# A change to a kernel

A Trainium2 kernel in raw Bass. Each change is traced through the code before it is run; then its result is given, and at the end why.

## The inputs

From the reference program:

~~~python
D_MODEL = 1024
BATCH = 1
SEQ = 512
DEPTH = 2
RET_HEADS = 4
RET_DK = 128
RET_DV = 128
FOX_HEADS = 8
FOX_DH = 64
D_FF = 2816
CHUNK = 128
Q_BLOCK = 128
ROPE_BASE = 10000.0
EPS = 1e-6
RET_QK = RET_HEADS * RET_DK
RET_V = RET_HEADS * RET_DV
FOX_W = FOX_HEADS * FOX_DH
IN_SPLITS = (RET_QK, RET_QK, RET_V, RET_V, FOX_W, FOX_W, FOX_W, FOX_HEADS, D_MODEL, D_MODEL)
IN_COLS = sum(IN_SPLITS)
BLOCK = 128
NORM_EPS = 1e-6
SWA_WINDOW = 128
SWA_HEADS = 4
SWA_KV_HEADS = 2
SWA_HEAD_DIM = 64
CONV_WIDTH = 256
CONV_K = 3
MLA_HEADS = 4
MLA_Q_RANK = 256
MLA_KV_RANK = 128
MLA_NOPE_DIM = 64
MLA_ROPE_DIM = 32
MLA_V_DIM = 64
ROPE_THETA = 10000.0
SB_HEADS = 4
SB_HEAD_DIM = 64
GROUP_WIDTH = 256
N_GROUPS = 4
D_MIX = GROUP_WIDTH * N_GROUPS
A_Q = SWA_HEADS * SWA_HEAD_DIM
A_KV = SWA_KV_HEADS * SWA_HEAD_DIM
SB_W = SB_HEADS * SB_HEAD_DIM
D_IN = int(sum(IN_SIZES))
SPLIT_IDX = [int(v) for v in np.cumsum(IN_SIZES)[:-1]]
_drawn_inputs = setup_inputs
def setup_inputs(seed=0):
    out = dict(first_inputs(seed))
    for name, value in second_inputs(seed + 1).items():
        if name != "x":
            out[name + "_2"] = value
    return out
def setup_inputs(seed=0):
    import zlib
    import numpy as np
    out = dict(_drawn_inputs(seed))
    spreads = {}
    factors = {'ret_norm': 3.362,
     'norm_ffn2': 2.733,
     'attn_sinks_2': 8.0,
     'conv_b_2': 8.0,
     'mla_q_norm_2': 5.922,
     'mla_kv_norm_2': 3.596}
    for name, (base, spread) in spreads.items():
        noise = np.random.default_rng([zlib.crc32(name.encode()), seed]).standard_normal(out[name].shape)
        drawn = base * np.exp(spread * noise) if base else spread * noise
        out[name] = __import__('jax').numpy.asarray(drawn.astype(out[name].dtype))
    for name, factor in factors.items():
        out[name] = (out[name] * factor).astype(out[name].dtype)
    return out
~~~

## The kernel

This version passes the check below. Parts that the changes do not touch are left out, as marked.

~~~python
from contextlib import ExitStack
import numpy as np
import concourse.bass as bass
import concourse.mybir as mybir
F32 = mybir.dt.float32
F32R = mybir.dt.float32r
I32 = mybir.dt.int32
BF16 = mybir.dt.bfloat16
ALU = mybir.AluOpType
ACT = mybir.ActivationFunctionType
AX_X = mybir.AxisListType.X
P = 128
D, S, DEPTH, F = 1024, 512, 2, 2816
KD = D // P
TT = S // P
KF = F // P
RH, RDK = 4, 128
# ... lines 18 to 22 left out
MH, M_NOPE, M_ROPE, M_V, QR, KVR = 4, 64, 32, 64, 256, 128
# ... lines 24 to 30 left out
TM_COLS = KR_AT + KR_W
EPS = 1e-6
NEG = -1e31
UNITS = 8
# ... lines 35 to 41 stand in the diff
PLAINS = (6, 4, 4, 4)
SEVENS = tuple(KF - n for n in PLAINS)
PLAIN_AT = tuple(sum(PLAINS[:f]) for f in range(2 * DEPTH))
SEVEN_AT = tuple(sum(SEVENS[:f]) for f in range(2 * DEPTH))
# ... lines 46 to 67 left out
BT_CONV = BT_DK + 2
BT_GATE = BT_CONV + 6
BT_WOUT = BT_GATE + KD
LAYER2 = BT_WOUT + KD
SECOND = DEPTH * LAYER1
# ... lines 73 to 89 left out
class At:
    def __init__(self, four, more):
        self.four, self.more = four, more
    def __add__(self, panels):
        return At(self.four, self.more + panels)
    def fours(self, count):
        return At(self.four + count, self.more)
    @property
    def slot(self):
        return self.more % SLOTS
    def done(self, panels=1):
        return self.four * SLOTS + (self.more + panels)
    @property
    def raw(self):
        return self.more % RAW_SLOTS
    def landed(self):
        return (self.four * (SLOTS // RAW_SLOTS) + (self.more // RAW_SLOTS + 1)) * 16
class Steps:
    def __init__(self, sem, *names, started=0):
        self.sem, self.names, self.n, self.started = sem, names, len(names), started
    def at(self, round_, name):
        return self.sem, round_ * self.n + (self.names.index(name) + 1 + self.started)
    def before(self, round_):
        return self.sem, round_ * self.n + self.started
def build(nc, stream, x_in, vec, const, mask, decay, rope, ff_w, pos, rows, out):
    ctx = ExitStack()
    with ctx:
# ... lines 117 to 120 left out
        def sem(name):
            return ctx.enter_context(nc.semaphore(name))
        psum = ctx.enter_context(nc.psum_tensor("bank", [P, 8 * S], F32))
        bank = [psum[:, i * S:(i + 1) * S] for i in range(8)]
# ... lines 125 to 136 left out
        rstd = sb("rstd", [P, S])
        stds = sb("stds", [P, 2 * TT])
        std_col, std2 = stds[:, 0:TT], stds[:, TT:2 * TT]
        cols = sb("cols", [P, 2 * TT])
        rstd_col, r1_col = cols[:, 0:TT], cols[:, TT:2 * TT]
        raw = sb("raw", [P, RAW_SLOTS, PANEL])
        gap("wl", 192)
        wl = sb("wl", [P, SLOTS, PANEL], F32R)
        wh = sb("wh", [P, SLOTS, PANEL], F32R)
# ... lines 146 to 331 left out
        g_post = sb("g_post", [P, D], F32, out_mem)
        g_next = sb("g_next", [P, D], F32, out_mem)
        hn = sb("hn", [P, 2, D], F32, out_mem)
# ... lines 335 to 338 left out
        zrest, zstd, zinv, xsum, xstd, xinv = (sb(name, [P, TT], F32, out_mem)
                                               for name in ("zrest", "zstd", "zinv", "xsum", "xstd", "xinv"))
        gap("ygh", 352, out_mem)
        ygh = sb("ygh", [P, KD, S], F32R, out_mem)
        ygl = sb("ygl", [P, KD, S], F32R, out_mem)
        out_mem.close()
        hyb.close()
# ... lines 346 to 363 stand in the diff
        fin_sq = Steps(sem("final_squares_act"), "SQ")
        fin_acc = Steps(sem("final_squares_dve"), "ACC")
        fin_sd = Steps(sem("final_act"), "S2")
        fin_r = Steps(sem("final_dve"), "R1", "A", "B", "R2")
        fin_x = Steps(sem("final_x_dve"), "X")
        chain_col_pe = Steps(sem("chain_col_pe"), "COL")
        chain_bc_pe = Steps(sem("chain_bc_pe"), "BC")
        chain_sd = Steps(sem("chain_act"), "SD")
        chain = Steps(sem("chain_dve"), "RC", "H", "L", "DH", "DG", "RB")
# ... lines 373 to 383 left out
        gated = Steps(sem("gate_act"), "S")
# ... lines 385 to 388 left out
        ffs = Steps(sem("forget_dve"), "H", "L", "Z", "ZB", "LF", "C", "CH", "CL0", "CL1")
# ... lines 390 to 393 left out
        ret_sc, ret_pv, ret_tr = (Steps(sem(f"ret_{k}_pe"), "P") for k in ("scores", "values", "turned"))
        ret = Steps(sem("ret_dve"), "Q", "QC", "QS", "QR", "K", "KC", "KS", "KR", "G0", "P0", "P1", "P2", "P3", "G1")
        ret_end = Steps(ret.sem, "Q", "QC", "QS", "QR", "K", "KC", "KS", "KR", "P0", "P1", "P2", "P3", "G0", "G1")
        ret_n = Steps(sem("ret_norm_dve"), "RC", "N0", "N1", "N2", "N3")
        ret_y = Steps(sem("ret_out_dve"), "Y", "YL")
        ret_sw = Steps(sem("ret_swap_act"), "Q0", "Q1", "K0", "K1")
        ret_sq = Steps(sem("ret_norm_act"), "S0", "S1", "S2", "S3", "SD")
        ret_h = Steps(sem("ret_out_act"), "YH")
        fx_set = sem("fox_set_dve")
        fx_s = [Steps(sem(f"fox_scores_{e}_pe"), "P") for e in "ab"]
        fx_v = Steps(sem("fox_values_pe"), "P")
        fx_t = [Steps(sem(f"fox_turned_{e}_pe"), "T0", "T1", "T2") for e in "ab"]
        fx_q = Steps(sem("fox_qk_dve"), "Q", "K")
# ... lines 407 to 412 left out
        fx_x = [Steps(sem(f"fox_exp_{e}_act"), "X1", "X0") for e in "ab"]
# ... lines 414 to 423 left out
        mla = Steps(sem("mla_q_dve"), "Z", "KC", "KM", "KR", *[f"{w}{h}" for h in range(MH) for w in "CSR"])
# ... lines 425 to 429 left out
        conv = Steps(sem("conv_dve"), "C", "X", "U", "A", "B", "D", "G", "Y")
        mla_sc = Steps(sem("mla_scores_pe"), "SC")
        mla_mx = Steps(sem("mla_max_dve"), "M", "N")
        mla_ex = Steps(sem("mla_exp_act"), "X")
# ... lines 434 to 445 left out
        swa_ex = Steps(sem("swa_exp_act"), "X", "K")
# ... lines 447 to 450 left out
        swa_dve = Steps(sem("swa_values_dve"), "E", "Q", "R")
        swa_ev = Steps(sem("swa_turned_probs_act"), "E0")
        sb_sc = Steps(sem("stick_scores_pe"), "Z")
# ... lines 454 to 473 left out
        out_sq = Steps(sem("out_squares_act"), "H", "Q0", "Q1", "Q2", "Q3")
        out_sd = Steps(sem("out_std_act"), "SD")
        out_rest = Steps(sem("out_rest_dve"), "B")
        post = Steps(sem("post_dve"), "RC", "Z0", "Z1", "X")
        next_sq = Steps(sem("next_act"), "Q", "SD")
        next_h = Steps(sem("next_dve"), "RC", "H")
# ... lines 480 to 484 left out
        HALVES = (slice(0, FDH), slice(FDH, P))
# ... lines 486 to 489 left out
        KEY_ROWS = slice(64, 64 + KR_W)
# ... lines 491 to 494 left out
        STICK_BANKS = ((2, 3, 4), (1, 5, 0))
        PIECES = ((0, 0, 512), (1, 512, 512), (2, 1024, 256))
        FILL_BANK = (0, 1, 0, 1, 0, 1, 0, 1, 7, 7, 7, 7, 7, 6)
# ... lines 498 to 504 stand in the diff
            rest = KF - KT_MAJOR
            return range(d * rest // UNITS, (d + 1) * rest // UNITS)
        def place(name, q):
            b = 4 * (1 - q)
            at = {"Q4": b * S, "Q3": b * S + HALF, "Q7": (b + 1) * S, "Q5": (b + 1) * S + HALF,
                  "Q2": (b + 2) * S, "Q6": (b + 2) * S + HALF, "Q1": 7 * S + q * HALF}[name]
            return slice(at, at + HALF)
        def two_places(a, b, q):
            a, b = place(a, q).start, place(b, q).start
            return psum[:, a:2 * b - a].rearrange("p (t c) -> p t c", c=b - a)[:, :, 0:HALF]
        def twice(t):
            return t.rearrange("p (t c) -> p t c", t=1).to_broadcast([P, 2, t.shape[1]])
        def block_at(base, name, c):
            s, half = {"A11": (0, 0), "A22": (0, 1), "S3": (1, 0), "S1": (1, 1), "A12": (2, c % 2),
                       "S2": (3, 0), "S4": (3, 1)}[name]
            return (base + s).slot, slice(half * BLOCK, (half + 1) * BLOCK)
# ... lines 521 to 533 left out
                return xh[:, U_FIRST + kt, :], xl[:, U_FIRST + kt, :]
            return urh[:, kt - KT_MAJOR, :], url[:, kt - KT_MAJOR, :]
        def hidden_ahead(kt):
            return [k for k in (kt + U_FIRST, kt + U_FIRST + 2 if kt >= KT_MAJOR - 2 else KF) if k < KF]
# ... lines 538 to 552 stand in the diff
            with sp.Fori(1, N_PANELS // RAW_SLOTS) as g:
                for n in range(RAW_SLOTS):
                    sp.wait_ge(split_lo, g * RAW_SLOTS + (n + 1 - RAW_SLOTS))
                    sp.dma_start(raw[:, n, :], stream[g * RAW_SLOTS + n]).then_inc(raw_in[n], 16)
# ... lines 557 to 565 stand in the diff
        def _(gp):
            starts = [At(l * (LAYER1 // SLOTS), a) for l in range(DEPTH) for a in (0, AT_FFN2)]
            def load(f, c):
                at = starts[f] + 2 * (PLAINS[f] + c)
# ... lines 570 to 574 left out
                gp.dma_start(s31[:, c % 2, :, :], stream[at.done(0)].rearrange("p (a b) -> p a b", b=BLOCK))\
                  .then_inc(sum_load, 16)
            def add(f, c):
                at = starts[f] + 2 * (PLAINS[f] + c) + 1
                gp.wait_ge(sum_load, (SEVEN_AT[f] + c + 1) * 16)
                gp.dma_start(s31[:, c % 2, :, :], twice(stream[at.done(0)][:, 0:BLOCK]), accum_op=ALU.add)\
                  .then_inc(sum_add[c % 2], 16)
            for f in range(2 * DEPTH):
                load(f, 0)
                for c in range(SEVENS[f]):
                    add(f, c)
# ... lines 586 to 588 left out
        def _(pe):
# ... lines 590 to 596 left out
            def panel_ready(at):
                pe.wait_ge(split_lo, at.done())
# ... lines 599 to 617 left out
            def ffn_in(f, n, idx, first_banks):
                late = n == 0
                def pair(j, at, it, first):
                    q = 2 * (j % 2)
                    a, b = (bank[i] for i in (first_banks if first and j == 0 else (q, q + 1)))
                    if first:
                        if j < 2:
                            pe.wait_ge(*resid.at(n * KD + (1 if j == 0 else KD - 1), "X"))
# ... lines 626 to 634 stand in the diff
                                last = mm3(o[:], ((at + half).slot, unit(side * 4 + i)), xh[:, k, :], xl[:, k, :],
                                           k == 0, k == KD - 1)
                        last.then_inc(panel_done, 1)
                        if first and j == late:
                            if half == 1:
                                chain_bc(n, 7)
                            else:
                                if late:
                                    pe.wait_ge(const_in, 16)
                                chain_col(n, 6)
                for j in range(PLAINS[f]):
                    pair(j, idx + 2 * j, PLAIN_AT[f] + j, j < 2 + late)
            def ffn_seven(f, idx):
                base = idx + 2 * PLAINS[f]
                def product(q, name, c, weights, moving):
                    s, cols = block_at(base, weights, c)
# ... lines 651 to 998 left out
            def hybrid(m):
                q0 = At(0, SECOND + m * LAYER2)
# ... lines 1001 to 1201 left out
                for group in ((0,), (1,), (2, 3)) if m < DEPTH - 1 else ((0,), (1,), (2,), (3,)):
                    for j, k in enumerate(READY):
# ... lines 1204 to 1206 left out
                        for t in group:
                            last = by_token(bank[OUT_BANKS[1][t]][:], t, k, ygh, ygl, at, c, j == 0, j == KD - 1)
# ... lines 1209 to 1217 left out
                for t, tiles, turned in ((0, first, None), (1, first, None), (0, rest, 2), (1, rest, None),
                                         (2, first, 3), (2, rest, None), (3, first, None), (3, rest, None)):
                    pe.wait_ge(*next_lo.at(t, "AB"[tiles is rest]))
                    for k in tiles:
                        at = q0 + LAYER2 + k // 2
                        panel_ready(at)
                        c = slice(k % 2 * S, k % 2 * S + TM_COLS)
                        last = by_token(bank[4 + t][:, 0:TM_COLS], t, k, xh, xl, at, c, k == 0, k == KD - 1)
                        if t == TT - 1 and k % 2 == 1:
# ... lines 1227 to 1233 stand in the diff
                p0 = At(l * (LAYER1 // SLOTS), 0)
                ffn_in(l * 2, l * 3, p0, FIRST_BANKS[0])
                ffn_seven(l * 2, p0)
                ffn_out(l * 2, p0 + FFN_IN)
                n = l * 3 + 1
                for t in range(TT):
                    pe.wait_ge(*resid.at(n * KD + t, "X"))
# ... lines 1241 to 1250 left out
                for k in range(KD):
                    c = slice(k * FF_W, k * FF_W + P)
# ... lines 1253 to 1271 left out
        def _(act):
            def high(at, first=False):
                act.wait_ge(raw_in[at.raw], at.landed())
                if not first:
                    act.wait_ge(panel_done, at.done(1 - SLOTS))
                act.activation(wh[:, at.slot, :], raw[:, at.raw, :], ACT.Copy).then_inc(split_hi, 1)
            def squares(n, after=None):
                for d in range(KD):
                    act.wait_ge(*resid.at(n * KD + d, "X"))
# ... lines 1281 to 1292 left out
            def ffn_in(f, idx):
                late = f == 0
# ... lines 1295 to 1297 left out
                def high_a(i, c):
                    at = panel_at(base, i, c)
                    act.wait_ge(raw_in[at.raw], at.landed())
                    act.wait_ge(panel_done, base.done(-3) if i is None and c == 0 else at.done(-1))
                    act.activation(wh[:, base.slot, :], raw[:, at.raw, :], ACT.Copy).then_inc(split_hi, 1)
                def high_a12(i, c):
                    at = panel_at(base, i, c) + 1
                    act.wait_ge(raw_in[at.raw], at.landed())
                    act.wait_ge(panel_done, base.done(-1) if i is None and c < 2 else at.done(-3))
                    s, cols = block_at(base, "A12", c)
                    act.activation(wh[:, s, cols], raw[:, at.raw, BLOCK:PANEL], ACT.Copy).then_inc(split_hi, 1)
                def high_s24(i, c):
                    act.wait_ge(split_lo, panel_at(base, i, c).done(2))
# ... lines 1311 to 1314 left out
                    act.activation(wh[:, (base + 3).slot, :], s24[:].rearrange("p a b -> p (a b)"), ACT.Copy).then_inc(w_hi.sem, 1)
                def high_s31(i, c):
# ... lines 1317 to 1321 left out
                    act.activation(wh[:, (base + 1).slot, :], s31[:, c % 2, :, :].rearrange("p a b -> p (a b)"), ACT.Copy)                       .then_inc(w_hi.sem, 1)
# ... lines 1323 to 1574 left out
            def hybrid(m):
                q0 = At(0, SECOND + m * LAYER2)
                def ahead(tile, tiles=1):
                    for i in range(tile, tile + tiles):
                        if q0.more + i + LEAD < N_PANELS:
                            high(q0 + i + LEAD)
# ... lines 1581 to 1636 left out
                for h in range(MH):
# ... lines 1638 to 1653 left out
                    act.activation(prt[:, h % 2, 6 * P:10 * P], bank[6][:], ACT.Copy).then_inc(mla_ev.sem, 1)
                    act.wait_ge(*mla_pe.at(it, "T2"))
                    act.activation(prt[:, h % 2, P:3 * P], bank[5][:, 0:2 * P], ACT.Copy).then_inc(mla_ev.sem, 1)
# ... lines 1657 to 1669 left out
                for h in range(SWH):
# ... lines 1671 to 1676 left out
                    act.activation(prt[:, h % 2, 4 * P:8 * P], bank[6][:], ACT.Copy).then_inc(swa_ev.sem, 1)
# ... lines 1678 to 1696 left out
                for h in range(BH):
# ... lines 1698 to 1716 left out
                    act.activation(y_sb[:, :, h * BDH:(h + 1) * BDH],
                                   bank[6][:, 0:TT * BDH].rearrange("p (t c) -> p t c", c=BDH),
                                   ACT.Copy).then_inc(sb_act.sem, 1)
# ... lines 1720 to 1725 left out
                def gate_hi(j):
                    act.wait_ge(*gate_y.at(m * KD + j, "Y"))
                    act.activation(ygh[:, READY[j], :], yg[:, j % 2, :], ACT.Copy).then_inc(gate_h.sem, 1)
                for d in range(KD):
                    act.wait_ge(*gate_in.at(m * KD + d, "G"))
                    act.activation(gates[:, d, :], gates[:, d, :], ACT.Silu).then_inc(gate_s.sem, 1)
                    if d == 1:
                        gate_hi(0)
# ... lines 1734 to 1748 stand in the diff
                                          accum_out=zsum[:, 0, t:t + 1])
                last.then_inc(out_sq.sem, 1)
                act.wait_ge(sqrt_set, m + (DEPTH + 1))
                def out_std(t):
                    if t < TT - 1:
                        act.wait_ge(*out_pe.at(m, f"T{t}"))
                    else:
                        act.wait_ge(panel_done, (q0 + BT_WOUT).done(KD))
                    act.activation(gates[:, TT + t, :], bank[OUT_BANKS[1][t]][:], ACT.Square,
                                   accum_out=zsum[:, 1, t:t + 1]).then_inc(out_sq.sem, 1)
                    act.wait_ge(*out_rest.at(m, "B"))
                    act.wait_ge(*out_sq.at(m, f"Q{t}"))
                    act.activation(zstd[:, t:t + 1], zsum[:, 1, t:t + 1], ACT.Sqrt, bias=zrest[:, t:t + 1],
                                   scale=1.0 / D).then_inc(out_sd.sem, 1)
                def next_std(t):
                    act.wait_ge(*post.at(m * TT + t, "X"))
                    squares = slice(t % 2 * 2, t % 2 * 2 + 2)
# ... lines 1766 to 1768 left out
                    act.wait_ge(*next_sq.at(t, "Q"))
                    act.activation(xstd[:, t:t + 1], xsum[:, t:t + 1], ACT.Sqrt, bias=eps[:], scale=1.0 / D)\
                       .then_inc(next_sq.sem, 1)
                def next_high(t):
                    act.wait_ge(*next_tr.at(t, "T"))
                    for c in range(2):
                        act.activation(xh[:, c * (KD // 2):(c + 1) * (KD // 2), t * P:(t + 1) * P],
                                       bank[OUT_BANKS[c][t]][:].rearrange("p (d c) -> p d c", c=P), ACT.Copy)\
# ... lines 1777 to 1786 left out
                ahead(BT_WOUT + 5, 2)
                next_high(1)
                out_std(2)
                out_std(3)
                ahead(BT_WOUT + 7, 2)
                next_std(2)
# ... lines 1793 to 1810 stand in the diff
            high(At(0, 1 + LEAD))
            high(At(0, 2 + LEAD))
            act.wait_ge(const_in, 16)
# ... lines 1814 to 1820 left out
            for l in range(DEPTH):
                p0 = At(l * (LAYER1 // SLOTS), 0)
                ffn_in(l * 2, p0)
                ffn_out(l * 2, l * 3 + 1, p0 + FFN_IN)
                act.wait_ge(*resid.at((l * 3 + 1) * KD + KD - 1, "X"))
# ... lines 1826 to 1858 left out
        def _(dve):
            def low(at):
                dve.wait_ge(split_hi, at.done())
                dve.tensor_tensor(wl[:, at.slot, :], raw[:, at.raw, :], wh[:, at.slot, :].bitcast(F32),
                                  ALU.subtract).then_inc(split_lo, 1)
            def prepare(n, d, g):
                gain = gains2[:, d:d + 1] if n == FINAL else vecs[:, g * KD + d:g * KD + d + 1]
                dve.wait_ge(*resid.at(n * KD + d, "X"))
                dve.tensor_scalar(xh[:, d, :], x[:, d, :], gain, None, ALU.mult).then_inc(prep.sem, 1)
                dve.wait_ge(*prep.at(n * KD + d, "XH"))
                dve.scalar_tensor_tensor(out=xl[:, d, :], in0=x[:, d, :], scalar=gain,
                                         in1=xh[:, d, :].bitcast(F32), op0=ALU.mult,
                                         op1=ALU.subtract).then_inc(prep.sem, 1)
            def add_squares(n, d):
# ... lines 1873 to 1875 left out
                else:
                    dve.wait_ge(*acc.at(n * KD + d - 1, "ACC"))
                    dve.tensor_tensor(ssq[:], ssq[:], (sq, diag)[d % 2][:], ALU.add).then_inc(acc.sem, 1)
# ... lines 1879 to 1900 left out
            def norm_chain(n, b, between=None):
                dve.wait_ge(*chain_sd.at(n, "SD"))
# ... lines 1903 to 1912 left out
            def ffn_in(f, n, idx, first_banks):
                late = n == 0
# ... lines 1915 to 1942 left out
                def sum_2(i, c):
# ... lines 1944 to 1947 left out
                    dve.tensor_tensor(s24[:, 0, :], s31[:, c % 2, 1, :], raw[:, at.raw, 0:BLOCK], ALU.add)                       .then_inc(split_lo, 1)
                def low_a12(i, c):
                    at = panel_at(base, i, c) + 1
                    dve.wait_ge(split_hi, at.done(1))
                    s, cols = block_at(base, "A12", c)
                    dve.tensor_tensor(wl[:, s, cols], raw[:, at.raw, BLOCK:PANEL], wh[:, s, cols].bitcast(F32),
                                      ALU.subtract)
                def sum_4(i, c):
                    at = panel_at(base, i, c) + 1
                    dve.wait_ge(split_lo, at.done(0))
                    dve.tensor_tensor(s24[:, 1, :], s24[:, 0, :], raw[:, at.raw, BLOCK:PANEL], ALU.add)                       .then_inc(split_lo, 1)
                def low_s24(i, c):
                    dve.wait_ge(*w_hi.at(r(i, c), "S24"))
                    dve.tensor_tensor(wl[:, (base + 3).slot, :], s24[:].rearrange("p a b -> p (a b)"), wh[:, (base + 3).slot, :].bitcast(F32),
                                      ALU.subtract).then_inc(w_lo.sem, 1)
                def low_s31(i, c):
                    dve.wait_ge(*w_hi.at(r(i, c), "S31"))
                    dve.tensor_tensor(wl[:, (base + 1).slot, :], s31[:, c % 2, :, :].rearrange("p a b -> p (a b)"),
                                      wh[:, (base + 1).slot, :].bitcast(F32), ALU.subtract).then_inc(w_lo.sem, 1)
                def add_a(i, c):
# ... lines 1968 to 1970 left out
                    dve.tensor_tensor(gate_w2[:, q, 0:3:2, :], two_places("Q2", "Q6", q), twice(first_out[:, q, :]),
                                      ALU.add).then_inc(added.sem, 1)
                def add_b(i, c):
# ... lines 1974 to 1976 left out
                    dve.tensor_tensor(w34[:], two_places("Q7", "Q5", q), twice(gate_w2[:, q, 2, :]), ALU.add)                       .then_inc(added.sem, 1)
                def add_c(i, c):
# ... lines 1979 to 1981 left out
                    dve.tensor_tensor(gate_w2[:, q, 1, :], psum[:, place("Q3", q)], w34[:, 1, :], ALU.add)                       .then_inc(added.sem, 1)
                def add_d(i, c):
                    dve.tensor_tensor(up[:], two_places("Q4", "Q5", c % 2), twice(w34[:, 0, :]), ALU.add)                       .then_inc(added.sem, 1)
                def hidden_tile(i, c):
                    dve.wait_ge(*gated.at(r(i, c), "S"))
# ... lines 1987 to 2011 left out
                if PLAINS[f] == 4:
# ... lines 2013 to 2033 left out
                    low_a(None, 0)
                    sum_2(None, 0)
                    moving_low("T3", XN[0, 1], "HT3")
# ... lines 2037 to 2044 stand in the diff
                    if not late:
                        low(idx + 4)
                        low(idx + 5)
# ... lines 2048 to 2098 left out
            def hidden_low(f, kt):
                dve.wait_ge(*u_hi.at(f * KF + kt, "H"))
                h, l = u_place(kt)
                dve.tensor_tensor(l, hid[:, kt, :], h.bitcast(F32), ALU.subtract).then_inc(u_lo.sem, 1)
            def ffn_out(f, n, idx):
# ... lines 2104 to 2118 left out
                for d in range(KD):
# ... lines 2120 to 2125 left out
                    dve.scalar_tensor_tensor(out=x[:, d, :], in0=bank[(4 + d) % 8][:], scalar=0.5,
                                             in1=x[:, d, :], op0=ALU.mult, op1=ALU.add).then_inc(resid.sem, 1)
# ... lines 2128 to 2133 left out
            def ret_norm(it):
                dve.wait_ge(*ret_sq.at(it, "SD"))
# ... lines 2136 to 2397 left out
            def hybrid(m):
                q0 = At(0, SECOND + m * LAYER2)
                def ahead(tile, tiles=1):
                    for i in range(tile, tile + tiles):
                        if q0.more + i + LEAD < N_PANELS:
                            low(q0 + i + LEAD)
# ... lines 2404 to 2534 left out
                def gate_load(g):
                    dve.wait_ge(panel_done, (q0 + BT_GATE + g).done())
                    normed(gates[:, g, :], bank[FILL_BANK[6 + g]][:], gate_in)
                    if g < KD - 2:
                        ahead(BT_GATE + g)
# ... lines 2540 to 2574 left out
                for h in range(SWH):
# ... lines 2576 to 2588 left out
                    dve.wait_ge(*swa_dve.at(it, "Q"))
                    dve.reciprocal(sinv[:, h, :], ssum[:, h % 2, :]).then_inc(swa_dve.sem, 1)
# ... lines 2591 to 2598 left out
                    if h == SWH - 1:
                        dve.wait_ge(*gn_act.at(m, "Q1"))
                        dve.tensor_tensor(cgs[:], cgs[:], cxs[:], ALU.add).then_inc(gn.sem, 1)
# ... lines 2602 to 2617 left out
                dve.reciprocal(ginv[:, 0:2, :], gstd[:, 0:2, :]).then_inc(gn.sem, 1)
# ... lines 2619 to 2628 left out
                dve.reciprocal(ginv[:, 2:4, :], gstd[:, 2:4, :]).then_inc(gn.sem, 1)
# ... lines 2630 to 2632 left out
                def gated(j):
                    d, it = READY[j], m * KD + j
                    if j >= 2:
                        dve.wait_ge(*gate_l.at(it - 2, "L"))
                    if d // 2 == 1:
                        if d == 2:
                            dve.wait_ge(*gn_pe.at(m, "BC"))
                            for c in range(2):
                                dve.scalar_tensor_tensor(out=y_conv[:, c, :], in0=y_conv[:, c, :],
                                                         scalar=vecs[:, bass.ds(m * KD + (V_GRP + 2 + c), 1)],
                                                         in1=bank[0][:], op0=ALU.mult, op1=ALU.mult)\
                                   .then_inc(gn.sem, 1)
                        dve.wait_ge(*gn.at(m, f"B{d - 2}"))
                        dve.tensor_tensor(yg[:, j % 2, :], y_conv[:, d - 2, :], gates[:, d, :], ALU.mult)\
                           .then_inc(gate_y.sem, 1)
                    else:
                        i = (0, None, 1, 2)[d // 2]
                        dve.wait_ge(*gate_s.at(m * KD + d, "S"))
                        dve.wait_ge(*gn_pe.at(m, f"T{i}"))
                        dve.scalar_tensor_tensor(out=yg[:, j % 2, :], in0=bank[GROUP_BANKS[i][d % 2]][:],
                                                 scalar=vecs[:, bass.ds(m * KD + (V_GRP + d), 1)], in1=gates[:, d, :],
                                                 op0=ALU.mult, op1=ALU.mult).then_inc(gate_y.sem, 1)
                def gated_lo(j):
                    dve.wait_ge(*gate_h.at(m * KD + j, "H"))
                    dve.tensor_tensor(ygl[:, READY[j], :], yg[:, j % 2, :], ygh[:, READY[j], :].bitcast(F32),
# ... lines 2658 to 2678 stand in the diff
                    if m < DEPTH - 1 and t >= 2:
                        dve.wait_ge(*next_tr.at(t - 2, "T"))
                    for c in range(2):
# ... lines 2682 to 2693 stand in the diff
                                      hn[:, t % 2, :].rearrange("p (a s) -> p a s", s=S), ALU.add)\
                       .then_inc(post.sem, 1)
                def next_normed(t):
                    dve.wait_ge(*next_sq.at(t, "SD"))
                    dve.reciprocal(xinv[:, t:t + 1], xstd[:, t:t + 1]).then_inc(next_h.sem, 1)
                    dve.wait_ge(*next_h.at(t, "RC"))
                    dve.scalar_tensor_tensor(out=hn[:, t % 2, :],
# ... lines 2701 to 2703 left out
                def next_low(t):
                    for c in range(2):
                        tiles, tok = slice(c * (KD // 2), (c + 1) * (KD // 2)), slice(t * P, (t + 1) * P)
                        dve.wait_ge(*next_hi.at(t, "AB"[c]))
                        dve.tensor_tensor(xl[:, tiles, tok],
                                          bank[OUT_BANKS[c][t]][:].rearrange("p (d c) -> p d c", c=P),
                                          xh[:, tiles, tok].bitcast(F32), ALU.subtract).then_inc(next_lo.sem, 1)
# ... lines 2711 to 2719 left out
                ahead(BT_WOUT + 5, 2)
                next_low(1)
                residual(2)
                ahead(BT_WOUT + 7, 2)
                next_normed(2)
                residual(3)
                next_low(2)
# ... lines 2727 to 2745 stand in the diff
            for d in range(KD):
                add_squares(0, d)
                if d == 3:
                    low(At(0, LEAD))
            low(At(0, 1 + LEAD))
            low(At(0, 2 + LEAD))
# ... lines 2752 to 2757 left out
            for l in range(DEPTH):
                p0 = At(l * (LAYER1 // SLOTS), 0)
# ... lines 2760 to 2765 left out
                dve.tensor_tensor(ffl[:], ffraw[:], ffh[:].bitcast(F32), ALU.subtract).then_inc(ffs.sem, 1)
# ... lines 2767 to 2777 left out
                dve.tensor_tensor(fz[0:FF_W], bank[4][0:FF_W, :], rstd[0:FF_W, :], ALU.mult).then_inc(ffs.sem, 1)
                dve.wait_ge(*ffs.at(l, "Z"))
                dve.tensor_scalar(fz[0:FF_W], fz[0:FF_W], vecs[0:FF_W, bass.ds(l + V_BF, 1)], None, ALU.add)\
                   .then_inc(ffs.sem, 1)
                for h in range(RH):
# ... lines 2783 to 2786 left out
                    if h == 0:
                        dve.wait_ge(*ffs_act.at(l, "LN"))
                        dve.scalar_tensor_tensor(out=fz[0:FF_W], in0=fz[0:FF_W], scalar=0.0, in1=fa[0:FF_W],
                                                 op0=ALU.min, op1=ALU.subtract).then_inc(ffs.sem, 1)
                        dve.wait_ge(*ffs.at(l, "LF"))
                        dve.tensor_tensor_scan(cum[0:FF_W, :], ones[0:FF_W, 0:1].to_broadcast([FF_W, S]), fz[0:FF_W], 0.0,
                                               ALU.mult, ALU.add).then_inc(ffs.sem, 1)
# ... lines 2794 to 2800 left out
                    elif h == 1:
                        dve.wait_ge(*ffs.at(l, "CL1"))
                        for e, half in enumerate(HALVES[::-1]):
                            dve.memset(qlc[half, e, :].bitcast(F32), -FDH ** 0.5).then_inc(fx_set, 1)
                            dve.memset(kgh[half, e, :].bitcast(F32), 0.0).then_inc(fx_set, 1)
# ... lines 2806 to 2809 left out
                for d in range(KD):
                    dve.wait_ge(panel_done, (p0 + AT_WOUT + d).done())
                    dve.tensor_tensor(x[:, d, :], bank[2 + 3 * (d % 2)][:], x[:, d, :], ALU.add).then_inc(resid.sem, 1)
# ... lines 2813 to 2822 left out
            for d in range(1, KD):
# ... lines 2824 to 2826 left out
                dve.tensor_tensor(x2[:, 0, :], x2[:, 0, :], x2[:, d, :], ALU.add).then_inc(fin_acc.sem, 1)
            def both_norms(between):
                dve.wait_ge(*chain_sd.at(FINAL, "SD"))
                dve.reciprocal(r1_col, std_col).then_inc(fin_r.sem, 1)
# ... lines 2831 to 2835 left out
                dve.reciprocal(std2, std_col).then_inc(fin_r.sem, 1)
# ... lines 2837 to 2846 left out
def table_of_constants():
# ... lines 2848 to 2854 left out
    half = M_ROPE // 2
# ... lines 2856 to 2876 left out
def rope_table():
    half = RDK // 2
# ... lines 2879 to 2893 left out
    both = w_in.reshape(2, KD // 2, P, 2, KF, P).transpose(4, 0, 2, 3, 1, 5)
    both = both.reshape(2 * KF, P, 2, BLOCK)
# ... lines 2896 to 2898 left out
    both = both.reshape(2 * KF, P, PANEL)
# ... lines 2900 to 2903 left out
def first_layer(a, l):
# ... lines 2905 to 2910 left out
    late = ret[-2:].copy()
# ... lines 2912 to 2918 left out
def second_layer(a, l):
# ... lines 2920 to 2923 left out
    half = M_ROPE // 2
# ... lines 2925 to 2939 left out
def kernel(**inputs):
# ... lines 2941 to 2945 left out
    stream = np.concatenate(panels)
# ... lines 2947 to 2982 left out
~~~

## The check

Each version is built for the chip and then run in the instruction-level simulator with its race detector on. The run must end, and the outputs must be finite and agree with the reference within bounds. A version can fail by a data race, a semaphore race, a deadlock, NaN or inf, wrong values, a read of memory that it has not written, or a refusal by the build. The simulator fills memory that was never written with NaN and refuses most reads of bytes that still belong to an earlier tile. The race detector takes semaphore waits and drains, with what follows from them, as order. Queue order serves between TensorE's matmuls and transposes, except in the row-tile case below; on another engine it does not order a compute instruction's write after an earlier compute instruction's read, whatever the distance. It also counts as data races, when nothing orders them, two engines on one PSUM bank and 32-partition quadrant, reads included; two matmuls from different row tiles of one tiling mode into one bank and quadrant; and two Pool instructions in which different Q7 cores both read or both write the same 16 partitions, the cores being counted from each operand's start partition. A wait on an engine's compute instruction covers its earlier compute instructions. Most reads of SBUF or PSUM bytes last written under another tensor's name are refused, padding included.

## Change 1, to the kernel above

~~~diff
--- before.py
+++ after.py
@@ -35,7 +35,7 @@
 PANEL = UNITS * P
 RAW_SLOTS, SLOTS = 2, 4
 LEAD = 3
-X_PARTS = 4
+X_PARTS = (0, 1, 2, 4, 6, KD)
 KT_MAJOR = 16
 HALF = S // 2
 BLOCK = PANEL // 2
@@ -346,18 +346,19 @@
         raw_in = [sem(f"raw_in{i}") for i in range(RAW_SLOTS)]
         split_hi, split_lo = sem("split_hi_act"), sem("split_lo_dve")
         panel_done = sem("panel_done")
-        x_part = [sem(f"x_part{i}") for i in range(X_PARTS)]
+        raw_half = sem("raw_half")
+        x_part = [sem(f"x_part{i}") for i in range(len(X_PARTS) - 1)]
         vec_in, const_in, pos_in = sem("vec_in"), sem("const_in"), sem("pos_in")
         mask_in = sem("mask_in")
         tab_in = sem("tab_in")
         memsets = sem("memsets")
         mask_set = sem("mask_set")
         stored = sem("stored")
-        half_tile = sem("half_tile_dve")
+        tail = Steps(sem("last_tile_dve"), "G0", "G1", "RC", "X0", "X1")
         resid = Steps(sem("residual_dve"), "X")
         prep = Steps(sem("prep_dve"), "XH", "XL")
         acc = Steps(sem("squares_dve"), "ACC")
-        warm_set = sem("warm_set_dve")
+        start_set = Steps(sem("start_dve"), "WARM", "HALF")
         start_h = sem("start_operand_act")
         prep_sq = Steps(sem("prep_act"), "SQ")
         gains_set = sem("both_gains_dve")
@@ -498,7 +499,7 @@
         CONV_TILES = 3 * (CONV_W // P)
         GROUP_BANKS = ((4, 5), (0, 1), (2, 3))
         OUT_BANKS = ((4, 5, 6, 7), (0, 1, 2, 3))
-        X_TURNED = ((0, 1, 2), (3, 4, 5), (6, None, 7))
+        X_TURNED = ((0, 1, None), (2, 3, 4), (5, None, 6), (7, None, None))
         OFF = (0, 512, 896, 1152)
         FIRST_BANKS = ((4, 5), (4, 0))
         def rest_done(d):
@@ -538,15 +539,21 @@
         def u_free(idx, kt):
             before = kt - U_FIRST - U_RING if kt < KT_MAJOR else kt - KT_MAJOR + U_FIRST
             return idx.done(before + 1)
+        def x_tiles(i):
+            return slice(X_PARTS[i], X_PARTS[i + 1])
+        def first_panel(t, part):
+            cols = slice(part * 2 * P, (part + 1) * 2 * P)
+            return t.rearrange("p (s c) -> p s c", c=BLOCK)[:, :, cols]
         block = ctx.enter_context(nc.Block())
         @block.sync
         def _(sp):
-            sp.dma_start(raw[:, 0, :], stream[0]).then_inc(raw_in[0], 16)
+            sp.dma_start(first_panel(raw[:, 0, :], 0), first_panel(stream[0], 0)).then_inc(raw_half, 16)
             sp.dma_start(vecs[:], vec).then_inc(vec_in, 16)
+            sp.dma_start(first_panel(raw[:, 0, :], 1), first_panel(stream[0], 1)).then_inc(raw_in[0], 16)
+            sp.dma_start(x[:, x_tiles(2), :], x_in[:, x_tiles(2), :]).then_inc(x_part[2], 16)
             sp.dma_start(raw[:, 1, :], stream[1]).then_inc(raw_in[1], 16)
-            for i in range(X_PARTS // 2, X_PARTS):
-                d = slice(i * KD // X_PARTS, (i + 1) * KD // X_PARTS)
-                sp.dma_start(x[:, d, :], x_in[:, d, :]).then_inc(x_part[i], 16)
+            for i in (3, 4):
+                sp.dma_start(x[:, x_tiles(i), :], x_in[:, x_tiles(i), :]).then_inc(x_part[i], 16)
             sp.dma_start(cst[:], const).then_inc(const_in, 16)
             sp.dma_start(mask32[:], mask).then_inc(mask_in, 16)
             sp.dma_start(posi[:], pos).then_inc(pos_in, 16)
@@ -557,9 +564,9 @@
             for t in range(TT - 1):
                 sp.wait_ge(*post.at((DEPTH - 1) * TT + t, "X"))
                 sp.dma_start(out[t], x[:, 2 * t:2 * t + 2, :]).then_inc(stored, 16)
-            sp.wait_ge(half_tile, 1)
+            sp.wait_ge(*tail.at(0, "X0"))
             sp.dma_start(out[TT - 1, :, 0], x[:, KD - 2, :]).then_inc(stored, 16)
-            sp.wait_ge(*post.at(DEPTH * TT - 1, "X"))
+            sp.wait_ge(*tail.at(0, "X1"))
             sp.dma_start(out[TT - 1, :, 1], x[:, KD - 1, :]).then_inc(stored, 16)
             sp.wait_ge(stored, 16 * (TT + 1))
         @block.gpsimd
@@ -626,9 +633,15 @@
                     else:
                         pe.wait_ge(*fin.at(it - 2, "B"))
                     for half in range(2):
-                        panel_ready(at + half)
+                        begins = late and j == half == 0
+                        if begins:
+                            pe.wait_ge(*start_set.at(0, "HALF"))
+                        else:
+                            panel_ready(at + half)
                         for i in range(KD // 2):
                             k = half * (KD // 2) + i
+                            if begins and i == 2:
+                                panel_ready(at)
                             if first and j == 0:
                                 x_ready(n, k)
                             for side, o in enumerate((a, b)):
@@ -1227,7 +1240,7 @@
                             last.then_inc(panel_done, 1)
                     if turned:
                         turn_next(turned)
-            pe.wait_ge(warm_set, 1)
+            pe.wait_ge(*start_set.at(0, "WARM"))
             for _ in range(5):
                 pe.matmul(bank[7][:], rstd[:, 0:P], rstd[:], start=True, stop=True)
             for l in range(DEPTH):
@@ -1734,15 +1747,22 @@
                         gate_hi(1)
                     elif d == 5:
                         ahead(BT_GATE + KD - 2)
+                        gate_hi(2)
                     elif d == 6:
+                        gate_hi(3)
                         ahead(BT_GATE + KD - 1)
-                for j in range(2, KD):
-                    gate_hi(j)
+                gate_hi(4)
+                ahead(BT_WOUT)
+                gate_hi(5)
+                gate_hi(6)
+                ahead(BT_WOUT + 1)
+                gate_hi(7)
                 act.activation(root[:], eps[:], ACT.Sqrt).then_inc(sqrt_set, 1)
+                ahead(BT_WOUT + 2)
                 act.dma_start(g_post[:], rows[2 * m]).then_inc(rows_in, 16)
                 if m < DEPTH - 1:
                     act.dma_start(g_next[:], rows[2 * m + 1]).then_inc(rows_in, 16)
-                ahead(BT_WOUT, KD // 2 + 1)
+                ahead(BT_WOUT + 3, 2)
                 act.wait_ge(panel_done, (q0 + BT_WOUT).done(KD // 2))
                 for t in range(TT):
                     last = act.activation(gates[:, t, :], bank[OUT_BANKS[0][t]][:], ACT.Square,
@@ -1793,18 +1813,21 @@
                 next_high(2)
                 next_std(3)
                 next_high(3)
-            for i in range(X_PARTS // 2):
-                d = slice(i * KD // X_PARTS, (i + 1) * KD // X_PARTS)
-                act.dma_start(x[:, d, :], x_in[:, d, :]).then_inc(x_part[i], 16)
+            for i in range(2):
+                act.dma_start(x[:, x_tiles(i), :], x_in[:, x_tiles(i), :]).then_inc(x_part[i], 16)
             act.wait_ge(memsets, 1)
             act.activation(start_a[:], eps[:], ACT.Copy).then_inc(rg_act.sem, 1)
-            high(At(0, 0), True)
+            act.wait_ge(raw_half, 16)
+            act.activation(first_panel(wh[:, 0, :], 0), first_panel(raw[:, 0, :], 0), ACT.Copy).then_inc(start_h, 1)
             act.wait_ge(vec_in, 16)
             for d in range(KD):
-                if d % (KD // X_PARTS) == 0:
-                    act.wait_ge(x_part[d * X_PARTS // KD], 16)
+                if d in X_PARTS:
+                    act.wait_ge(x_part[X_PARTS.index(d)], 16)
                 act.activation(xh[:, d, :], x[:, d, :], ACT.Copy, scale=vecs[:, d:d + 1]).then_inc(start_h, 1)
-                if d == 2:
+                if d == 1:
+                    act.wait_ge(raw_in[0], 16)
+                    act.activation(first_panel(wh[:, 0, :], 1), first_panel(raw[:, 0, :], 1), ACT.Copy).then_inc(split_hi, 1)
+                if d == 3:
                     high(At(0, 1), True)
             high(At(0, 2), True)
             squares(0, lambda d: d == 3 and high(At(0, 3), True))
@@ -2037,8 +2060,8 @@
                     moving_low("T4", XN[1, 0], "HT4")
                     low_a12(None, 0)
                     sum_4(None, 0)
+                    low_s31(None, 0)
                     evicted(3)
-                    low_s31(None, 0)
                     product(3)
                 else:
                     evicted(0)
@@ -2658,21 +2681,45 @@
                                       ALU.subtract).then_inc(gate_l.sem, 1)
                 gated(0)
                 gated(1)
-                for j in range(2, KD):
-                    gated_lo(j - 2)
-                    if j == 2:
-                        gate_load(KD - 1)
-                    gated(j)
-                    if j in (2, 3):
-                        ahead(BT_GATE + KD - 4 + j)
-                gated_lo(KD - 2)
-                gated_lo(KD - 1)
-                ahead(BT_WOUT, KD // 2 + 1)
+                gated_lo(0)
+                gated_lo(1)
+                gate_load(KD - 1)
+                gated(2)
+                gated(3)
+                ahead(BT_GATE + KD - 2)
+                gated_lo(2)
+                gated(4)
+                gated_lo(3)
+                ahead(BT_GATE + KD - 1)
+                gated(5)
+                gated_lo(4)
+                ahead(BT_WOUT)
+                gated(6)
+                gated_lo(5)
+                ahead(BT_WOUT + 1)
+                gated(7)
+                gated_lo(6)
+                gated_lo(7)
+                ahead(BT_WOUT + 2, 3)
                 dve.wait_ge(*out_sq.at(m, "H"))
                 dve.tensor_scalar(zrest[:], zsum[:, 0, :], 1.0 / D, EPS, ALU.mult, ALU.add).then_inc(out_rest.sem, 1)
                 dve.wait_ge(rows_in, (3 if m else 2) * 16)
                 def residual(t):
                     it = m * TT + t
+                    if it == DEPTH * TT - 1:
+                        for c in range(2):
+                            if c:
+                                dve.wait_ge(*out_sq.at(m, f"Q{t}"))
+                            dve.tensor_tensor(hn[:, t % 2, c * S:(c + 1) * S], bank[OUT_BANKS[c][t]][:],
+                                              g_post[:, c * S:(c + 1) * S], ALU.mult).then_inc(tail.sem, 1)
+                        dve.wait_ge(*out_sd.at(it, "SD"))
+                        dve.reciprocal(zinv[:, t:t + 1], zstd[:, t:t + 1]).then_inc(tail.sem, 1)
+                        dve.wait_ge(*tail.at(0, "RC"))
+                        for c in range(2):
+                            dve.scalar_tensor_tensor(out=x[:, 2 * t + c, :], in0=hn[:, t % 2, c * S:(c + 1) * S],
+                                                     scalar=zinv[:, t:t + 1], in1=x[:, 2 * t + c, :],
+                                                     op0=ALU.mult, op1=ALU.add).then_inc(tail.sem, 1)
+                        return
                     dve.wait_ge(*out_sd.at(it, "SD"))
                     dve.reciprocal(zinv[:, t:t + 1], zstd[:, t:t + 1]).then_inc(post.sem, 1)
                     dve.wait_ge(*post.at(it, "RC"))
@@ -2682,12 +2729,6 @@
                         dve.scalar_tensor_tensor(out=hn[:, t % 2, c * S:(c + 1) * S], in0=bank[OUT_BANKS[c][t]][:],
                                                  scalar=zinv[:, t:t + 1], in1=g_post[:, c * S:(c + 1) * S],
                                                  op0=ALU.mult, op1=ALU.mult).then_inc(post.sem, 1)
-                        if it == DEPTH * TT - 1:
-                            dve.wait_ge(*post.at(it, f"Z{c}"))
-                            dve.tensor_tensor(x[:, 2 * t + c, :], x[:, 2 * t + c, :], hn[:, t % 2, c * S:(c + 1) * S],
-                                              ALU.add).then_inc((half_tile, post.sem)[c], 1)
-                    if it == DEPTH * TT - 1:
-                        return
                     dve.wait_ge(*post.at(it, "Z1"))
                     tile = slice(2 * t, 2 * t + 2)
                     dve.tensor_tensor(x[:, tile, :], (x if m else xt)[:, tile, :],
@@ -2727,19 +2768,27 @@
                 next_normed(3)
                 next_low(3)
             dve.memset(eps[:], EPS).then_inc(memsets, 1)
-            dve.memset(rstd[:], 0.0).then_inc(warm_set, 1)
+            dve.memset(rstd[:], 0.0).then_inc(start_set.sem, 1)
             dve.memset(start_d[:, KD:KD + 1], 0.0).then_inc(rg.sem, 1)
-            low(At(0, 0))
+            def low_half(part):
+                dve.tensor_tensor(first_panel(wl[:, 0, :], part), first_panel(raw[:, 0, :], part),
+                                  first_panel(wh[:, 0, :], part).bitcast(F32), ALU.subtract)\
+                   .then_inc((start_set.sem, split_lo)[part], 1)
+            dve.wait_ge(start_h, 1)
+            low_half(0)
             dve.wait_ge(vec_in, 16)
             for d in range(KD):
-                if d % (KD // X_PARTS) == 0:
-                    dve.wait_ge(x_part[d * X_PARTS // KD], 16)
+                if d in X_PARTS:
+                    dve.wait_ge(x_part[X_PARTS.index(d)], 16)
                 dve.memset(start_d[:, d:d + 1], 0.0).then_inc(resid.sem, 1)
                 dve.memset(start_l[:, d:d + 1], 0.0).then_inc(prep.sem, 1)
-                dve.wait_ge(start_h, d + 1)
+                dve.wait_ge(start_h, d + 2)
                 dve.scalar_tensor_tensor(out=xl[:, d, :], in0=x[:, d, :], scalar=vecs[:, d:d + 1],
                                          in1=xh[:, d, :].bitcast(F32), op0=ALU.mult,
                                          op1=ALU.subtract).then_inc(prep.sem, 1)
+                if d == 1:
+                    dve.wait_ge(split_hi, 1)
+                    low_half(1)
                 if d == 3:
                     low(At(0, 1))
             low(At(0, 2))
~~~

### Trace

1. Hunks in order.
- `X_PARTS` becomes the tuple (0,1,2,4,6,8), giving five `x_part` semaphores.
- `raw_half`, `tail` and `start_set` are added. `half_tile` and `warm_set` go.
- `X_TURNED` is regrouped from three rows to four.
- `x_tiles` and `first_panel` are added. The start DMAs on SP split panel 0 in two.
- The last two stores wait on `tail`.
- PE begins its first pair on `HALF` and warms up on `WARM`.
- ACT's `gate_hi` and `ahead` calls are reordered. ACT's start runs in halves.
- DVE's `low_s31` moves before `evicted(3)`. The DVE gate order changes.
- The last tile's residual is rewritten into `hn`, `zinv` and `x`. DVE's start runs in halves.

2. Shape of `first_panel`: PANEL is 1024 and BLOCK is 512, so the view is [128,2,512]. Part 0 takes columns 0:256 of each side and part 1 takes 256:512. PE uses `unit(side * 4 + i)`: i=0,1 are side columns 0:256 and i=2,3 are 256:512. The split sits exactly where `if begins and i == 2: panel_ready(at)` stands. Every byte of raw slot 0 is loaded once, 256+256 per side.

3. Who orders the first half? The DMA raises `raw_half` to 16. ACT waits on it, writes `wh` part 0 and raises `start_h` to 1. DVE waits `start_h` 1, then writes `wl` part 0. `start_set` stands at 1 after the `rstd` memset and 2 after `low_half(0)`. `WARM` is 1 and `HALF` is 2, both raised by DVE alone. The `HALF` wait therefore brings ACT's `wh` write with it.

4. Second half: `raw_in[0]` reaches 16 by part 1 only, which matches `landed()` for panel 0. ACT at d=1 raises `split_hi` to 1. DVE at d=1 waits `split_hi` 1, and `low_half(1)` raises `split_lo` to 1. Can SP's loop overwrite raw slot 0 early? With g=1, n=0 it waits `split_lo` 1. That follows both DVE halves, and through `start_h` and `split_hi` both ACT reads.

5. `start_h` counts: part 0 gives 1, and tile d gives d+2. DVE waits `d + 2`: 2 at d=0, 3 at d=1, 9 at d=7. Panel 1 is raised by ACT after d=3 as `split_hi` 2, and DVE's `low(At(0, 1))` at d=3 waits 2. Neither side waits backwards. Whether `x_ready` uses `start_h` is in left-out lines.

6. x parts: `d in X_PARTS` holds for 0,1,2,4,6, with indices 0 to 4. ACT loads parts 0 and 1, SP loads 2, 3 and 4; tiles 0..7 are covered once. `KD` in the tuple is never met by d.

7. `low_s31` before `evicted(3)`: does this close a cycle? It waits for ACT's S31, which overwrites slot `base+1`. Four panels earlier, that slot is plain panel idx+5, belonging to pair 2, and of the evictions pair 2 needs only `evicted(0)`. PE therefore does not need `evicted(3)` for it. The position of `high_s31` on ACT's queue relative to the activation for tile 3 is left out, so a cycle there can be neither shown nor excluded. The `wl` write still follows the same `w_hi` wait, and no other `w_lo` increment changes place.

8. `yg` double buffer in the new DVE order: 0, 1, lo0, lo1, load7, 2, 3, lo2, 4, lo3, 5, lo4, 6, lo5, 7, lo6, lo7. `gated(j)` waits `gate_l` of j-2. gated(3) has lo1 before it, gated(4) lo2, gated(5) lo3, gated(7) lo5. `gated_lo(j-2)` waits `gate_h`, so ACT's read of `yg` is over as well.

9. ACT against DVE. At d=1 ACT issues `gate_hi(0)` and `gate_hi(1)`, and these let lo0 and lo1 run. At d=5 ACT has Silu 0..5, then converts panel BT_GATE+9. Its raw slot needs low of BT_GATE+7, done by `gate_load(4)`. `gate_hi(2)` then needs gated(2), behind `gate_load(7)`, whose PE panel BT_GATE+7 is already split. If READY[2] were 6 or 7 this would block. READY's definition is left out. The conv branch has no `gate_s` wait, which suggests a tile of 4 or higher precedes it, and T1 (tiles 4, 5) is the natural one. `gate_hi(3)` after Silu 6 is fine with tile 5.

10. Stream interleave after that:
- DVE `ahead(BT_GATE + KD - 2)` precedes gated(4).
- ACT `ahead(BT_WOUT)` converts panel BT_WOUT+3. It needs low of BT_WOUT+1, which is that call, and `panel_done` through all gate panels.
- ACT `ahead(BT_WOUT + 1)` needs panel BT_WOUT finished. Two tiles per panel means READY[0], READY[1], so lo1 suffices. It follows `gate_hi(6)`, whose gated(6) precedes DVE's matching `ahead`.
- BT_WOUT+2 needs lo3 and low of BT_WOUT+3, both earlier.
- ACT's +3 and +4 need lo5 and lo7, and DVE issues both before `ahead(BT_WOUT + 2, 3)` can block.
- Totals are five calls on each engine, as before.

11. Last tile, m=1, t=3, it=7. G0 reads bank 7 without a new wait. The `out_sq` H wait above it follows `panel_done` for the first four panels and ACT's own read of bank 7. PE's second pass writes banks 0..3, so there is no bank conflict. G1 reads bank 3 after Q3 (5+5=10), which follows ACT's read of it and the PE panels.

12. Does G0 overwrite `hn[:, 1]` while residual(1) still reads it? DVE queue order does not serve. Residual(2) waits `post.at(6, "RC")`=25, above the 24 raised by residual(1)'s X, so that read is finished. This assumes `residual(2)` precedes `residual(3)` for the last m too.

13. RC is tail 3; the wait for 3 covers G0, G1 and `zinv`. X0 is 4 and X1 is 5, and SP waits those values before each store. The formula x + (bank*g)*zinv equals the old one apart from rounding. Each `scalar_tensor_tensor` has SBUF operands of [128,512] and a [128,1] scalar, which is legal. ACT's squares come before `out_sd`, which X0 still follows. Post values for it=7 have no printed waiter left.

14. `X_TURNED`: both forms name tiles 0..7 once in ascending order. Its consumers are left out; a loop fixed at three rows would break, and no printed line shows one.

15. Weighing: no printed line produces a fault. The riskiest new access is G0's write of `hn[:, 1]` ahead of the `out_sd` wait, closed by `dve.wait_ge(*post.at(it, "RC"))` in residual(2). Residual doubt lies in a deadlock from `low_s31`, READY or `X_TURNED`. The forecast is that the version passes.

Verdict before the run: it passes the check (chance of passing: 82 in 100).

### Result

The version passed the check.

## Why change 1 passed

A near version failed with a data race:

~~~text
PsumBankConflict: PSUM bank conflict (core 0): Activation READ(bank) and the earlier DVE READ(bank) both use PSUM bank 3, partitions 0-31, and nothing orders them: the earlier instruction is DVE instruction #2699 and engine Activation is only synchronized with DVE instructions through #2685.
Prior Instruction I-20203 : DVE TensorTensor wait:S[panel_done]>=460 out=[dt.float32@hn_set+1536:[[2048, 128], [1, 512]]] in=[dt.float32@bank_set+1536:[[4096, 128], [1, 512]], dt.float32@g_post_set+512:[[1024, 128], [1, 512]]] op=AluOpType.mult  update:S[last_tile_dve]++1
[cut]
~~~

From that version to this one:

~~~diff
--- before.py
+++ after.py
@@ -2710,5 +2710,5 @@
                         for c in range(2):
                             if c:
-                                dve.wait_ge(panel_done, (q0 + BT_WOUT).done(KD))
+                                dve.wait_ge(*out_sq.at(m, f"Q{t}"))
                             dve.tensor_tensor(hn[:, t % 2, c * S:(c + 1) * S], bank[OUT_BANKS[c][t]][:],
                                               g_post[:, c * S:(c + 1) * S], ALU.mult).then_inc(tail.sem, 1)
~~~

The place most easily broken is the last token tile's residual. The kernel before the change held every DVE read of the output banks behind `dve.wait_ge(*out_sd.at(it, "SD"))`, so ACT's squares were over. The change moves the two bank multiplies, G0 and G1, ahead of that wait.

G0 reads bank 7, which ACT squared earlier. The H wait above `residual` covers that read. G1 reads bank 3, `OUT_BANKS[1][3]`, the bank ACT squares for Q3. Here `dve.wait_ge(*out_sq.at(m, f"Q{t}"))` asks for 10 (5 for m=0, 5 for m=1), so ACT's read is finished first.

The near version waited on `panel_done` instead, printed as `S[panel_done]>=460`. ACT's Square of that bank waits on the same count. PE's write was ordered before both readers, but the readers were not ordered against each other. The message names ACT READ and DVE READ on bank 3, with the DVE TensorTensor that raises `last_tile_dve`.

The deciding rule is in the message and in the Trainium skill's page "PSUM — Partial Sum Buffer": two engines may not be on one bank and quadrant together, reads against reads included. That page measured ScalarE and VectorE reads colliding on trn2; this kernel on a chip is not run.

The trace in hindsight. The forecast was right. Step 11 decided it: G0 on bank 7 falls under the H wait, and G1 on bank 3 waits for Q3, recounted as 10. Step 15 ranked G0's write of `hn[:, 1]` as the riskiest access; its numbers hold (24 for residual(1)'s X, 25 for residual(2)'s RC), but the near run failed at the bank read of step 11.

Step 7 rested on the unseen position of `high_s31`, step 9 on a guess at `READY`, step 12 on residual order for the last m, and step 14 on unseen consumers of `X_TURNED`. The pass settles the deadlock doubts of steps 7 and 9 and shows no fault from steps 12 and 14 in the simulator.

To carry over. When a PSUM read is moved ahead of a wait on another reader's result, check that its new wait follows that reader's access to the bank, not merely the matmul that filled it.
